# A change to a kernel

A Trainium2 kernel in raw Bass. Each change is traced through the code before it is run; then its result is given, and at the end why.

## The inputs

From the reference program:

~~~python
D_MODEL = 1024
BATCH = 1
SEQ = 512
DEPTH = 1
CTX_LEN = 256
GRID_W = 64
EPS = 1e-6
N_ATTN_HEADS = 8
ATTN_DH = 64
ATTN_DV = 2 * ATTN_DH
ATTN_QK_DIM = N_ATTN_HEADS * 2 * ATTN_DH
ATTN_V_DIM = N_ATTN_HEADS * ATTN_DV
ATTN_SCALE = ATTN_DH ** -0.5
ATTN_QBLOCK = 128
ROPE_THETA = 10000.0
ROPE_AXIS_DIM = ATTN_DH // 2
D_SSD = D_MODEL
SSD_HEADDIM = 64
SSD_HEADS = D_SSD // SSD_HEADDIM
SSD_GROUPS = 4
SSD_HPG = SSD_HEADS // SSD_GROUPS
SSD_STATE = 128
SSD_CONV_W = 3
SSD_CHUNK = 64
XBC_DIM = D_SSD + 2 * SSD_GROUPS * SSD_STATE
IN_SPLITS = (ATTN_QK_DIM, 2 * ATTN_QK_DIM, 2 * ATTN_QK_DIM + ATTN_V_DIM, 2 * ATTN_QK_DIM + ATTN_V_DIM + D_SSD, 2 * ATTN_QK_DIM + ATTN_V_DIM + D_SSD + XBC_DIM, 2 * ATTN_QK_DIM + ATTN_V_DIM + D_SSD + XBC_DIM + 2 * SSD_HEADS)
IN_COLS = IN_SPLITS[-1] + 2 * D_MODEL
N_EXPERTS = 64
EXPERT_FF = 256
SHARED_FF = 256
TOP_K = 8
N_EXPERT_GROUPS = 8
TOPK_GROUPS = 4
ROUTED_SCALE = 2.5
MOE_BLOCK = 128
DEPTH_2 = 2
HEAD_DIM = 64
def setup_inputs(seed=0):
    out = dict(first_inputs(seed))
    for name, value in second_inputs(seed + 1).items():
        if name != "x":
            out[name + "_2"] = value
    return out
def setup_inputs(seed=0):
    import zlib
    import numpy as np
    out = dict(_drawn_inputs(seed))
    spreads = {}
    factors = {'lam_k2': 2.92, 'd_skip': 2.817, 'conv_b_2': 4.95}
    for name, (base, spread) in spreads.items():
        noise = np.random.default_rng([zlib.crc32(name.encode()), seed]).standard_normal(out[name].shape)
        drawn = base * np.exp(spread * noise) if base else spread * noise
        out[name] = jnp.asarray(drawn.astype(out[name].dtype))
    for name, factor in factors.items():
        out[name] = (out[name] * factor).astype(out[name].dtype)
    return out
~~~

## The kernel

This version passes the check below. Parts that the changes do not touch are left out, as marked.

~~~python
import itertools
import numpy as np
import concourse.bass as bass
from concourse import mybir
from contextlib import ExitStack
F32 = mybir.dt.float32
ACT = mybir.ActivationFunctionType
ALU = mybir.AluOpType
AX = mybir.AxisListType.X
P = 128
D = 1024
KD = D // P
SEQ = 512
NT = SEQ // P
CTX = 256
NC = CTX // P
EPS = 1e-6
GW = 512
SLOTS = 2
F32R = mybir.dt.float32r
RAW_SLOTS, PART = 4, 2048
# ... lines 22 to 27 stand in the diff
        self.sem, self.n = sem, 0
    def __call__(self, eng, ins):
        self.n += 1
        ins.then_inc(self.sem, 1)
        eng.wait_ge(self.sem, self.n)
class Ring:
# ... lines 34 to 39 left out
class Chip:
    def __init__(self, nc, ctx, t):
# ... lines 42 to 45 left out
        self.ps = ctx.enter_context(nc.psum_tensor("banks", [P, 8, GW], F32))
# ... lines 47 to 56 left out
        self.ring = Ring(self.sb(ctx, "weights", [P, SLOTS, KD * GW]),
                         [self.sem(f"weights_landed{i}") for i in range(SLOTS)], self.sem("weights_used"))
        self.gate = self.sb(ctx, "gate_rows", [P, 2, D])
        self.split = SplitRing(self)
# ... lines 61 to 66 left out
    def sb(self, ctx, name, shape, dt=F32, lined=True):
        if lined and shape[0] == P and int(np.prod(shape[1:])) >= 2 * P:
            self.line_up(ctx)
        self.uid += 1
        start = (self.nc.sbuf_base + 31) // 32 * 32
        tensor = ctx.enter_context(self.nc.sbuf_tensor(f"{name}_{self.uid}", shape, dt))
        self.placed[id(tensor)] = (tensor, name, start, shape)
        return tensor
    def rounded(self, tensor):
        _, name, start, shape = self.placed[id(tensor)]
        self.uid += 1
        return self.nc.alloc_sbuf_tensor_at(f"{name}_r_{self.uid}", shape, F32R, offset=start)
    def over(self, tensor, name, shape, dt, skip=0):
# ... lines 80 to 84 left out
    def sem(self, name):
        self.uid += 1
        s = self.nc.alloc_semaphore(f"{name}_{self.uid}")
        self.sems.append(s)
        return s
# ... lines 90 to 104 left out
        for at, k, w, src in parts:
# ... lines 106 to 136 left out
        self.kept, self.settled, self.lent = None, False, None
# ... lines 138 to 150 left out
        self.lent = self.highs % 2
# ... lines 152 to 187 left out
    def high(self, c, act):
        if self.high_made:
            self.high_made = False
            return
        n = self.highs
        self.highs += 1
        act.wait_ge(self.landed[n % RAW_SLOTS], self.fill[n])
        if n in self.borrowed:
            act.wait_ge(self.used, self.borrowed[n][1])
        elif n - 2 in self.borrowed:
            act.wait_ge(self.used, n - 3)
        elif n >= 2:
            act.wait_ge(self.used, n - 1)
        z = self.sizes[n]
        c.nc.scalar.activation(self.pair(n)[0][:, 0:z], self.raw[n % RAW_SLOTS][:, 0:z], ACT.Copy).then_inc(self.high_ready, 1)
# ... lines 203 to 210 left out
        high, low = self.pair(n)
# ... lines 212 to 221 left out
def split_stage(c, pairs):
    nc = c.nc
    with ExitStack() as s:
        rounded = c.sem("values_rounded")
        block = s.enter_context(nc.Block())
        @block.scalar
        def _(act):
            for high, _, values in pairs:
                nc.scalar.activation(high, values, ACT.Copy).then_inc(rounded, 1)
        @block.vector
        def _(dve):
            for n, (high, low, values) in enumerate(pairs):
                dve.wait_ge(rounded, n + 1)
# ... lines 235 to 241 left out
        c.split.owed = 0
    c.nc.tensor.matmul(out, lhs[0], rhs[1], start=False, stop=False)
    return c.nc.tensor.matmul(out, lhs[1], rhs[0], start=False, stop=stop)
def warm(c, bank, n):
    for _ in range(n):
        c.nc.tensor.matmul(c.ps[:, bank, 0:P], c.ident[:], c.ident[:], start=True, stop=True)
# ... lines 248 to 264 left out
        at = (2 * k + v) * P
# ... lines 266 to 314 left out
DH = 64
# ... lines 316 to 318 left out
def dilated_attention(c, triples, pair, tiles):
    nc = c.nc
    J = len(triples)
    with ExitStack() as s:
# ... lines 323 to 382 left out
        def _(act):
            for i in range(J + 4):
                if i < J:
                    act.wait_ge(biased, i + 1)
                    nc.scalar.activation(pr[:, i % 3], pr[:, i % 3], ACT.Exp, bias=nm[:, i % 3:i % 3 + 1],
                                         scale=DH ** -0.5, accum_out=total[:, i % 3:i % 3 + 1]).then_inc(expd, 1)
# ... lines 389 to 427 left out
def project_heads(c, jobs, src, ahead=None, given=None, spare=(), scratch=None, pool_work=None, beside=None, tables=None, late=None, first=None, begun=None, opened=None):
    nc = c.nc
    ready = len(begun.pairs) if begun else 0
# ... lines 431 to 434 left out
    with ExitStack() as s:
# ... lines 436 to 510 left out
        def _(act):
# ... lines 512 to 515 left out
            for i, (job, w) in enumerate(works):
# ... lines 517 to 521 left out
                if w["rope"]:
                    if r >= 2:
                        act.wait_ge(roped, r - 1)
                    nc.scalar.activation(raw[:, r % 2, 0:n], bank, ACT.Copy, scale=w.get("scale", 1.0)).then_inc(rawed, 1)
                    r += 1
                else:
                    if w.get("shape"):
                        bank = w["shape"](bank)
                    nc.scalar.activation(w["out"], bank, ACT.Copy, scale=w.get("scale", 1.0)).then_inc(left, 1)
# ... lines 531 to 533 left out
        def _(dve):
# ... lines 535 to 552 left out
            for i, (job, w) in enumerate(works):
# ... lines 554 to 557 left out
                if w["rope"]:
# ... lines 559 to 562 left out
                    nc.vector.scalar_tensor_tensor(raw_low[:, 0:n], c.ps[0:w["m"], i % 4, 0:n], w.get("scale", 1.0), raw[:, r % 2, 0:n].bitcast(F32), ALU.mult, ALU.subtract).then_inc(lowed, 1)
# ... lines 564 to 571 left out
class Rows:
    def __init__(self, c, s, rs, mean=None):
        self.rs = rs
        self.mean = c.sb(s, "mean_square", [P, NT]) if mean is None else mean
        self.squared, self.lifted = c.sem("rows_squared"), c.sem("rows_lifted")
        self.rooted = c.sem("rows_rooted")
    def square(self, c, act, t, junk):
        c.nc.scalar.activation(junk, c.x[:, t], ACT.Square, scale=1.0 / 32, accum_out=self.mean[:, t:t + 1]).then_inc(self.squared, 1)
    def root(self, c, pool, t):
        at = slice(t, t + 1)
# ... lines 582 to 584 left out
        c.nc.gpsimd.tensor_tensor(self.rs[:, at], self.mean[:, at], c.half[:, 0:1], ALU.pow).then_inc(self.rooted, 1)
class Turn:
    def __init__(self, c, row, xg, rs, rooted, banks, high, low):
        self.row, self.xg, self.rs, self.rooted, self.banks, self.high, self.low = row, xg, rs, rooted, banks, high, low
        self.weighted, self.turned = c.sem("turn_weighted"), c.sem("turn_turned")
        self.highs, self.lows = c.sem("turn_high"), c.sem("turn_low")
    def weigh(self, c, dve, t):
        if t >= 2:
            dve.wait_ge(self.turned, 2 * (t - 1))
        if self.rooted:
            dve.wait_ge(self.rooted, t + 1)
        c.nc.vector.scalar_tensor_tensor(self.xg[:, t % 2], c.x[:, t], self.rs[:, t:t + 1], self.row, ALU.mult, ALU.mult).then_inc(self.weighted, 1)
    def turn(self, c, pe, t, settle=False):
        pe.wait_ge(self.weighted, t + 1)
# ... lines 599 to 614 left out
class Residual:
    def __init__(self, c, s, gain, ft):
        self.gain, self.ft = gain, ft
        self.mean = c.sb(s, "branch_mean", [P, NT])
        self.rs = c.sb(s, "branch_rstd", [P, NT])
        self.done, self.squared, self.lifted = c.sem("res_done"), c.sem("res_squared"), c.sem("res_lifted")
        self.rooted, self.fed, self.added = c.sem("res_rooted"), c.sem("res_fed"), c.sem("res_added")
# ... lines 622 to 632 left out
    def root(self, c, pool, t):
        at = slice(t, t + 1)
# ... lines 635 to 637 left out
        c.nc.gpsimd.tensor_tensor(self.rs[:, at], self.mean[:, at], c.half[:, 0:1], ALU.pow).then_inc(self.rooted, 1)
    def add(self, c, dve, t):
        dve.wait_ge(self.rooted, t + 1)
# ... lines 641 to 647 left out
        self.c, self.res, self.rows, self.turn = c, res, rows, turn
    def act(self, act):
        c, res, rows, turn = self.c, self.res, self.rows, self.turn
# ... lines 651 to 667 left out
        c, res, rows = self.c, self.res, self.rows
# ... lines 669 to 709 left out
        c, res, rows, turn = self.c, self.res, self.rows, self.turn
# ... lines 711 to 726 left out
        c, res, rows = self.c, self.res, self.rows
# ... lines 728 to 762 left out
class TurnPlain(Turn):
    def weigh(self, c, dve, t):
        if t >= 2:
            dve.wait_ge(self.turned, 2 * (t - 1))
        dve.wait_ge(self.rooted, t + 1)
# ... lines 768 to 770 left out
    def out_v(self, c, dve, t):
        dve.wait_ge(self.turned, 2 * t + 1)
        for k in range(4):
            to, frm = self.block(c, k, t)
            c.nc.vector.tensor_scalar(to, frm, c.scale2[:, k:k + 1], c.shift2[:, k:k + 1], ALU.mult, ALU.add)
    def out_a(self, c, act, t):
        act.wait_ge(self.turned, 2 * t + 2)
        for k in range(4, KD):
            to, frm = self.block(c, k, t)
# ... lines 780 to 782 left out
        c, res, rows, turn = self.c, self.res, self.rows, self.turn
# ... lines 784 to 812 left out
def final_product(c, pe, res, place, n):
    weights = []
# ... lines 815 to 818 left out
        high, low = weights[hf]
# ... lines 820 to 829 left out
def project_norm(c, w, groups, lhs, gain, scratch, rows_of, ahead, begun, rows_late=None):
# ... lines 831 to 833 left out
        rows, turn = rows_of(s, scratch[1])
# ... lines 835 to 872 left out
def ffn(c, l, big, src, gain, next_rows, ahead, early, store, opened, following):
    nc, t = c.nc, c.t
    w_up, w_down = t["w_up_2"][l], t["w_down_2"][l]
    with ExitStack() as s:
        gT = big.rearrange("p (k n) -> p k n", n=SEQ)
        ready = len(opened.pairs)
# ... lines 879 to 883 left out
        conv, bias = columns[:, 0:3], columns[:, 3]
# ... lines 885 to 904 left out
        own, first, second = (own_high, own_low), (src[0][:, 0:4], src[0][:, 4:8]), (src[1][:, 0:4], src[1][:, 4:8])
# ... lines 906 to 957 left out
        def _(act):
# ... lines 959 to 967 left out
            for f in range(KF + 1):
# ... lines 969 to 972 left out
                if f < KF:
                    for v in range(2):
# ... lines 975 to 978 left out
                        nc.scalar.activation(a[:, f % 2, v], c.ps[:, 2 * (f % 4) + v], ACT.Identity, scale=conv[:, 2, ch:ch + 1],
                                             bias=bias[:, ch:ch + 1]).then_inc(begun, 1)
# ... lines 981 to 1069 left out
class ForgetBeside:
# ... lines 1071 to 1076 left out
        self.ready, self.summed, self.parted = c.sem("forget_ready"), c.sem("forget_summed"), c.sem("forget_parted")
    def sp(self, sp):
# ... lines 1079 to 1082 left out
        sp.dma_start(self.bf[:], t["b_f_2"].unsqueeze(0).to_broadcast([P, B_HEADS])).then_inc(self.landed, 16)
        sp.dma_start(fx.pick[:], t["pick"]).then_inc(self.landed, 16)
    def pe(self, pe, i, left):
# ... lines 1086 to 1091 left out
        if i == 5:
            pe.wait_ge(self.ready, 5)
# ... lines 1094 to 1098 left out
    def act(self, act, i):
        c, fx = self.c, self.fx
        if i == 3:
            act.wait_ge(self.ready, 1)
            c.nc.scalar.activation(fx.e, fx.e, ACT.Exp, scale=-1.0).then_inc(self.ready, 1)
            act.wait_ge(self.ready, 2)
            c.nc.scalar.activation(fx.e, fx.e, ACT.Ln, bias=1.0).then_inc(self.ready, 1)
# ... lines 1106 to 1108 left out
    def dve(self, dve, i, left):
        c, fx, lf = self.c, self.fx, self.lf
        if i == 2:
# ... lines 1112 to 1116 left out
            c.nc.vector.scalar_tensor_tensor(fx.e, fx.z, -1.0, fx.z, ALU.mult, ALU.max).then_inc(self.ready, 1)
        if i == 4:
            dve.wait_ge(self.ready, 3)
            for n in (0, 2):
                c.nc.vector.scalar_tensor_tensor(lf[:, :, n * B_HEADS:(n + 1) * B_HEADS], fx.z, 0.0, fx.e, ALU.min, ALU.subtract).then_inc(self.ready, 1)
# ... lines 1122 to 1147 left out
        at = c.split.highs % 2
# ... lines 1149 to 1163 left out
def fox(c, t, room):
    nc = c.nc
    U = KD * NT
# ... lines 1167 to 1169 left out
    own = slice(0, DH), slice(DH, P)
# ... lines 1171 to 1281 left out
def block2(c, out, y_dram, acc):
    nc, t = c.nc, c.t
    gains = t["norm_gains_2"]
    def row(sp, dst, src, landed):
        sp.dma_start(dst, src.to_broadcast([P, D])).then_inc(landed, 16)
# ... lines 1287 to 1290 left out
    with ExitStack() as s2:
        kept = [c.over(acc, f"weight_part{i}", [P, PART], F32R, i * PART) for i in range(2)]
        kept += [c.sb(s2, f"weight_part{i}", [P, PART], F32R) for i in range(2, 4)]
        c.split.kept = kept if c.split.highs % 2 else kept[2:4] + kept[0:2]
        rows = c.sb(s2, "norm_rows", [P, 2, D])
# ... lines 1296 to 1298 left out
        rs, mean = c.shift2[:, 0:NT], c.scale2[:, 0:NT]
# ... lines 1300 to 1316 left out
        with ExitStack() as s:
            plain = c.sb(s, "oT_parts", [P, 2, KA, SEQ])
            rounded = c.rounded(plain)
# ... lines 1320 to 1322 left out
            with ExitStack() as sa:
# ... lines 1324 to 1354 left out
                for cc in range(4):
                    own = slice(cc * P, (cc + 1) * P)
# ... lines 1357 to 1437 left out
        c.split.kept = None
# ... lines 1439 to 1486 left out
SSD_H, SSD_G, SSD_P = 16, 4, 64
TC = NC + NT
# ... lines 1489 to 1530 left out
def front(c, h, hc, low, lowc, lam, cond, subln, ssd_gain, yT, xt, btok, bT, cT, taps, bias, loads, conv_first):
    nc, t = c.nc, c.t
    flat = lambda a: a[:].rearrange("p a b -> p (a b)")
    with ExitStack() as s:
# ... lines 1535 to 1549 left out
        rs = spare[:, 1648:1648 + TC]
# ... lines 1551 to 1556 left out
        silud = c.sem("cond_silu")
        halved = c.sem("half_set")
        summed, lifted, rooted = c.sem("fr_summed"), c.sem("fr_lifted"), c.sem("fr_rooted")
        scaled, turned = c.sem("fr_scaled"), c.sem("fr_turned")
        taken_v, taken_a = c.sem("fr_taken_v"), c.sem("fr_taken_a")
        done, rowed, columned, ready = c.sem("ada_done"), c.sem("ada_rows"), c.sem("ada_columns"), c.sem("ada_ready")
# ... lines 1563 to 1569 left out
        def place(i, z):
            to, tile = dst[i]
            return to[:, 4 * z:4 * z + 4, tile * P:(tile + 1) * P]
        @block.sync
        def _(sp):
# ... lines 1575 to 1587 left out
            sp.dma_start(lv, t["lambdas"].unsqueeze(0).to_broadcast([P, 4, 64])).then_inc(lambda_in, 16)
# ... lines 1589 to 1593 left out
        def _(pe):
# ... lines 1595 to 1611 left out
            def columns_of(i):
                pe.wait_ge(rowed, i + 1)
                if i >= 2:
                    pe.wait_ge(ready, i - 1)
# ... lines 1616 to 1618 left out
            pe.wait_ge(silud, 1)
# ... lines 1620 to 1636 left out
        def _(act):
            def square(i):
                if i:
                    act.wait_ge(summed, i)
                nc.scalar.activation(sq, src[i], ACT.Square, scale=1.0 / 32, accum_out=ss[:, i:i + 1]).then_inc(summed, 1)
# ... lines 1642 to 1644 left out
            def high(k):
                m = mcol[k // 4][:, :, k % 4]
                nc.scalar.activation(h[0][:, k], low[:, k], ACT.Identity, scale=m[:, 0, 0:1], bias=m[:, 1, 0:1]).then_inc(highs, 1)
                nc.scalar.activation(hc[0][:, k], lowc[:, k], ACT.Identity, scale=m[:, 0, 1:2], bias=m[:, 1, 1:2]).then_inc(highs, 1)
            act.wait_ge(columns_in, 16)
            nc.scalar.activation(cond[:], columns[:, COND:COND + 16].rearrange("p (k w) -> p k w", w=2), ACT.Silu).then_inc(silud, 1)
# ... lines 1651 to 1662 left out
            act.wait_ge(ready, 2)
# ... lines 1664 to 1668 left out
            act.wait_ge(ready, 4)
# ... lines 1670 to 1672 left out
        def _(pool):
            for n, (a, z) in enumerate(((0, 2), (2, NT), (NT, TC))):
# ... lines 1675 to 1678 left out
                nc.gpsimd.tensor_tensor(rs[:, a:z], ss[:, a:z], c.half[:, 0:z - a], ALU.pow).then_inc(rooted, 1)
        @block.vector
        def _(dve):
            L = lambda ins: c.vlink(dve, ins)
            def scale(i):
                dve.wait_ge(rooted, 1 + (i >= 2) + (i >= NT))
                if i >= 2:
                    dve.wait_ge(turned, 2 * i - 2)
                nc.vector.tensor_scalar(xs[:, i % 2], src[i], rs[:, i:i + 1], None, ALU.mult).then_inc(scaled, 1)
# ... lines 1688 to 1695 left out
            def column(i):
                kind, half = 1 - i % 2, i // 2
                m = mcol[half][:, i % 2]
                at = ADA_B + 8 * kind + 4 * half
                dve.wait_ge(columned, i + 1)
                b = columns[:, at:at + 4].unsqueeze(2).to_broadcast([P, 4, 2])
                ps = c.ps[:, 2 + i % 2, 0:8].rearrange("p (k w) -> p k w", w=2)
                if kind:
                    g = columns[:, PRE_MIX + 4 * half:PRE_MIX + 4 * half + 4].unsqueeze(2).to_broadcast([P, 4, 2])
                    L(nc.vector.tensor_tensor(m, ps, b, ALU.add))
                    nc.vector.scalar_tensor_tensor(m, m, 1.0, g, ALU.add, ALU.mult).then_inc(ready, 1)
                else:
                    nc.vector.tensor_tensor(m, ps, b, ALU.add).then_inc(ready, 1)
# ... lines 1709 to 1749 left out
            dve.wait_ge(ready, 2)
# ... lines 1751 to 1762 left out
            dve.wait_ge(ready, 4)
# ... lines 1764 to 1768 left out
def ssd(c, s0, w_in, h, hc, xt, yT, drow, first):
    nc, t = c.nc, c.t
    HG = SSD_H // SSD_G
    GP = HG * SSD_P
    bT = c.sb(s0, "B_T", [P, SSD_G, CTX + SEQ])
# ... lines 1774 to 1783 left out
    column = lambda n: plan_of_rows[:, P + n:P + n + 1]
    IS_LOW, MOVES, STAYS, OWN, ONE = 0, 1, 5, 9, 11
# ... lines 1786 to 1789 left out
    def z_step(pe, g, tile, k):
        if g not in z_weights:
            z_weights[g] = [a.rearrange("p (k n) -> p k n", n=GP) for a in c.split.take(pe)]
        at = (g * NT + tile) * GP
        return mm3(c, early_z[:, at:at + GP], [a[:, k, tile * P:(tile + 1) * P] for a in h], [a[:, k] for a in z_weights[g]], k == 0, k == KD - 1)
    with ExitStack() as s:
        btok = c.sb(s, "B_tokens", [P, TC, SSD_G * P], lined=False)
        with ExitStack() as b:
            taps = c.sb(b, "taps", [P, 3, 16])
            bias = c.sb(b, "conv_bias", [P, 16])
            arow = c.sb(b, "a_row", [P, 2 * SSD_H])
            dbias = c.sb(b, "dt_bias", [P, 2 * SSD_H])
            spare = c.rounded(hs[1])
            c.split.kept = [spare[:, n] for n in range(NT)]
            def loads(sp, landed):
                sp.dma_start(arow[:], t["a_log"].rearrange("a d h -> a (d h)").to_broadcast([P, 2 * SSD_H])).then_inc(landed, 16)
                sp.dma_start(dbias[:], t["dt_bias"].rearrange("a d h -> a (d h)").to_broadcast([P, 2 * SSD_H])).then_inc(landed, 16)
                sp.dma_start(tri[:], t["tri"].rearrange("a p n -> p a n")).then_inc(landed, 16)
                sp.dma_start(drow[:], t["d_skip"].to_broadcast([P, SSD_H])).then_inc(landed, 16)
                sp.dma_start(plan_of_rows[:], t["exponent"]).then_inc(landed, 16)
                return 5
            first(btok, bT, cT, taps, bias, loads, conv_tiles(w_in))
            conv_project(c, w_in, h, hc, xt, bT, cT, btok, taps, bias, yT[:].rearrange("p k n -> p (k n)"))
            xparts = c.rounded(c.x)[:].rearrange("p t d -> p (t d)")
            exponents = xparts[:, PART:2 * PART].rearrange("p (t h n) -> p t h n", t=NT, h=HG)
            building_r = xparts[:, PART:PART + SEQ]
            building = building_r.bitcast(F32)
            sums = bT[0:96, :, 0:P]
# ... lines 1818 to 1823 stand in the diff
                c.split.buffers(c, bb)
                first_z = c.split.highs + 1
                in_place = [c.rounded(c.ring.buf)[:].rearrange("p s n -> p (s n)")[:, n * PART:(n + 1) * PART] for n in range(RAW_SLOTS)]
                high_rooms = [xparts[:, 0:PART], c.rounded(c.gate)[:].rearrange("p t d -> p (t d)")]
                for n in range(SSD_G):
                    at = first_z + n
# ... lines 1830 to 1841 left out
                def _(pe):
                    w = c.split.take(pe)
                    for bank, parts, n in ((3, hc, CTX), (2, h, SEQ)):
                        for k in range(KD):
                            last = mm3(c, c.ps[0:2 * SSD_H, bank, 0:n], [a[:, k * 32:(k + 1) * 32] for a in w], [a[:, k] for a in parts], k == 0, k == KD - 1)
# ... lines 1847 to 1870 left out
                def _(act):
# ... lines 1872 to 1875 left out
                    for n, (bank, a, z1) in enumerate(((3, 0, CTX), (2, CTX, CTX + SEQ))):
                        act.wait_ge(across, n + 1)
                        nc.scalar.activation(raw[:, a:z1], c.ps[0:2 * SSD_H, bank, 0:z1 - a], ACT.Copy).then_inc(rawed, 1)
                    act.wait_ge(step, 2)
                    nc.scalar.activation(dt[:], dt[:], ACT.Exp, scale=-1.0).then_inc(step, 1)
                    act.wait_ge(step, 3)
                    nc.scalar.activation(dt[:], dt[:], ACT.Ln, bias=1.0).then_inc(step, 1)
# ... lines 1883 to 1890 left out
                def _(dve):
# ... lines 1892 to 1902 left out
                    nc.vector.tensor_tensor(da[:], dt[:], arow[:].unsqueeze(1).to_broadcast([P, TC, 32]), ALU.mult).then_inc(step, 1)
                    nc.vector.tensor_scalar(z[:], dt[:], TINY, None, ALU.max).then_inc(step, 1)
        c.split.kept = None
        units = [(tile, g) for pair in ((0, 2), (1, 3)) for tile in range(NT) for g in pair]
        heads4 = lambda a: a.rearrange("p (h q) -> p h q", q=SSD_P)
        def rows_of(i):
            tile, g = units[i]
            return xt[:, tile + NC, g * GP:(g + 1) * GP]
        with ExitStack() as b:
            wt = [ex[:, :, n:n + 16] for n in (16, 48)]
            xw = c.sb(b, "x_weighted", [P, 2, D], lined=False)
            weighted = [c.sem(f"st_weighted{i}") for i in range(2)]
            outer = c.sem("st_outer")
            wt_ready = c.sem("st_weights")
            kept = c.sem("st_kept")
            termed, rounded, split = c.sem("st_terms"), c.sem("st_terms_rounded"), c.sem("st_terms_split")
            z_half = c.sem("st_z_half")
            block = b.enter_context(nc.Block())
            plan = []
            for n in range(5):
                plan.append((0, n, max(n - 1, 0), max(n - 2, 0) if n else None))
                plan.append((1, (1, 0, 5, 4, 3)[n], (3, 3, 2, 1, 0)[n], (None, 3, 3, 2, 1)[n]))
            def weighs(i):
                d, ch, _, _ = plan[i]
                return xw[:, i % 2], xt[:, ch], wt[d][:, ch]
            @block.scalar
            def _(act):
# ... lines 1930 to 1967 stand in the diff
                        nc.gpsimd.tensor_copy(masks[:, ONES], c.ident[:])
            @block.tensor
            def _(pe):
                nc.tensor.matmul(c.ps[:, 7], pick, sums, start=True, stop=True).then_inc(termed, 1)
                left = z_steps[DT_Z + KD:]
                for i, (d, ch, _, _) in enumerate(plan):
                    if i:
                        for g, tile, k in left[ST_Z * (i - 1):ST_Z * i]:
                            if (g, tile, k) == (1, 2, 0):
                                pe.wait_ge(split, 1)
# ... lines 1978 to 1984 stand in the diff
                        last = nc.tensor.matmul(c.ps[:, 2 * (i % 2) + g // 2, (g % 2) * GP:(g % 2 + 1) * GP],
# ... lines 1986 to 1991 stand in the diff
                for d in range(2):
                    nc.vector.tensor_tensor(wt[d], dt[:, :, 16 * d:16 * d + 16], wt[d], ALU.mult).then_inc(wt_ready, 1)
                for i, (d, ch, to, frm) in enumerate(plan):
                    if i >= 2:
                        dve.wait_ge(kept, i - 1)
                    new = hs[d][:, to]
                    psum = c.ps[:, 2 * (i % 2):2 * (i % 2) + 2].rearrange("p b n -> p (b n)")
                    if frm is None:
                        dve.wait_ge(outer, i + 1)
                        nc.vector.tensor_copy(new, psum).then_inc(kept, 1)
                    else:
                        L(nc.vector.tensor_tensor(new.rearrange("p (h q) -> p h q", q=SSD_P), hs[d][:, frm].rearrange("p (h q) -> p h q", q=SSD_P),
# ... lines 2004 to 2022 stand in the diff
        skipped = c.sem("so_skip")
        mixed = c.sem("so_mixed")
        diag = c.sem("so_diagonal")
        ready = c.sem("so_ready")
        z_done = c.sem("so_z")
        silud = c.sem("so_silu")
        gated = c.sem("so_gated")
        squared = c.sem("so_squared")
        lifted = c.sem("so_lifted")
        rooted = c.sem("so_rooted")
        block = s.enter_context(nc.Block())
        U = len(units)
        late = [g >= 2 for _, g in units]
# ... lines 2036 to 2042 stand in the diff
                    if i >= 2:
                        pool.wait_ge(ready, i - 1)
                    nc.gpsimd.tensor_tensor(heads4(skip[i % 2]), heads4(rows_of(i)), drow[:, HG * g:HG * (g + 1)].unsqueeze(2).to_broadcast([P, HG, SSD_P]),
                                            ALU.mult).then_inc(skipped, 1)
                j = i - 2
                if j < 0:
                    continue
                at = slice(j, j + 1)
                pool.wait_ge(squared, j + 1)
# ... lines 2052 to 2057 stand in the diff
                if i < U:
# ... lines 2059 to 2078 stand in the diff
                                                start=True, stop=True)
                    last.then_inc(done, 1)
                if i:
                    j = i - 1
                    b = 4 * (j % 2)
                    pe.wait_ge(mixed, j + 1)
                    for hd in range(HG):
                        last = nc.tensor.matmul(c.ps[:, b, GP + hd * SSD_P:GP + (hd + 1) * SSD_P], E[:, j % 3, 0, hd],
                                                rows_of(j)[:, hd * SSD_P:(hd + 1) * SSD_P], start=True, stop=True)
                    last.then_inc(diag, 1)
                if i < U and late[i]:
                    if tile == 0:
                        w = [a.rearrange("p (k n) -> p k n", n=GP) for a in c.split.take(pe)]
                    pe.wait_ge(expd, i + 1)
                    for k in range(KD):
                        last = mm3(c, c.ps[:, 4 * (i % 2) + 1, 0:GP], [a[:, k, tok] for a in h], [a[:, k] for a in w], k == 0, k == KD - 1)
                    last.then_inc(z_done, 1)
            pe.wait_ge(ready, U - 1)
            warm(c, 3, 14)
        @block.scalar
        def _(act):
            def square(j):
                act.wait_ge(gated, j + 1)
# ... lines 2102 to 2111 stand in the diff
                act.wait_ge(decayed, i + 1)
                nc.scalar.activation(E[:, i % 3].rearrange("p d h n -> p (d h n)"), c.ps[:, b + 1:b + 3].rearrange("p b n -> p (b n)"), ACT.Exp).then_inc(expd, 1)
                if i >= 2:
                    square(i - 2)
                if i == 4:
                    c.split.high(c, act)
                if late[i]:
                    n = lates(i)
                    act.wait_ge(z_done, n + 1)
                    nc.scalar.activation(sz[n % 2], c.ps[:, b + 1, 0:GP], ACT.Silu).then_inc(silud, 1)
            square(U - 2)
            square(U - 1)
# ... lines 2124 to 2132 stand in the diff
                if i:
                    tile, g = units[j]
                    ch = tile + NC
                    dve.wait_ge(done, j + 1)
                    if j:
                        dve.wait_ge(ready, j)
                    for d in range(2):
                        last = nc.vector.tensor_tensor(heads4(off[:, d * GP:(d + 1) * GP]), heads4(c.ps[:, 4 * (j % 2) + 3, d * GP:(d + 1) * GP]),
                                                       ex[:, ch, 32 * d + HG * g:32 * d + HG * (g + 1)].unsqueeze(2).to_broadcast([P, HG, SSD_P]), ALU.mult)
                    L(last)
# ... lines 2143 to 2158 stand in the diff
                        gate = sz[lates(j) % 2]
                    else:
                        at = (g * NT + tile) * GP
                        gate = z_kept[:, at:at + GP]
# ... lines 2163 to 2170 stand in the diff
        g, d, side, part, hd = r // 32, r // 16 % 2, r // 8 % 2, r // 4 % 2, r % 4
        sign = 1.0 if (d == 0) == (side == 0) else -1.0
        sel[32 * d + 16 * d + 4 * g + hd, r] = sign
        if side:
            sel[64 + 16 * d + 4 * g + hd, r] = 1.0
        sel[r, P] = -float(part)
        for other in range(4):
            sel[r, P + 1 + other] = float(side == 0 and hd == other)
            sel[r, P + 5 + other] = float(side == 1 and hd == other)
# ... lines 2180 to 2183 left out
def z_tiles(w_in):
    GP = D // SSD_G
    return [[(KD, GP, cols(w_in, Z0 + g * GP, GP))] for g in range(SSD_G)]
def conv_tiles(w_in):
    return [[(KD, P, cols(w_in, XBC0 + n * P, P))] for n in range(16)]
def dt_tiles(w_in):
    return [[(KD, 2 * SSD_H, cols(w_in, DT0, 2 * SSD_H))]]
def conv_project(c, w_in, h, hc, xt, bT, cT, btok, taps, bias, scratch):
    nc = c.nc
    N = 16
    ALL = CTX + SEQ
    parts = lambda i: ((0, CTX), (CTX, ALL)) if i < 12 else ((CTX, ALL),)
    with ExitStack() as s:
# ... lines 2197 to 2202 left out
        silud = c.sem("cp_silu")
# ... lines 2204 to 2216 left out
        def _(pe):
            for i in range(N + 1):
# ... lines 2219 to 2226 left out
                if i and i - 1 < 12:
                    j = i - 1
                    pe.wait_ge(silud, j + 1)
# ... lines 2230 to 2240 left out
        def _(act):
            c.split.high(c, act)
            for i in range(N + 2):
                if i + 1 < N:
                    c.split.high(c, act)
                if i < N:
                    act.wait_ge(done, i + 1)
                    if i >= 2:
                        act.wait_ge(silud, i - 1)
# ... lines 2250 to 2256 left out
                    nc.scalar.activation(feature(i), ua[:, i % 2, a:], ACT.Silu).then_inc(silud, 1)
# ... lines 2258 to 2346 left out
def diff_units(c, hh, qT, qp, kh, kl, v, o_low, o_parts, lam, gcol, scratch, following, opened):
# ... lines 2348 to 2350 left out
    U = len(units)
    halves_of = slice(0, 64), slice(64, P)
    with ExitStack() as s:
# ... lines 2354 to 2374 left out
        lifted, rooted, scaled = c.sem("du_lifted"), c.sem("du_rooted"), c.sem("du_scaled")
# ... lines 2376 to 2389 left out
        def _(pool):
            def root(j):
# ... lines 2392 to 2396 left out
                nc.gpsimd.tensor_tensor(ss[:, at], ss[:, at], c.half[:, 0:1], ALU.pow).then_inc(rooted, 1)
# ... lines 2398 to 2400 left out
            def parts(i):
# ... lines 2402 to 2404 left out
                if i >= 6:
                    pool.wait_ge(rooted, i - 5)
# ... lines 2407 to 2481 left out
        def _(act):
            def take_out(m):
                act.wait_ge(out_turned, m + 1)
                nc.scalar.activation(place(o_low, m), c.ps[:, 7, 3 * P:4 * P], ACT.Copy, scale=gcol[:]).then_inc(out_full, 1)
# ... lines 2486 to 2488 left out
            for i in range(1, U + 6):
# ... lines 2490 to 2504 left out
                if 0 <= j < U:
# ... lines 2506 to 2510 left out
                    nc.scalar.activation(ob[:, j % 3], c.ps[:, 7, 2 * P:3 * P], ACT.Copy, scale=rl[:, j % 4, 0:1]).then_inc(boxed, 1)
                if j >= 3:
                    take_out(j - 3)
                if 0 <= j < U:
                    act.wait_ge(boxed, j + 1)
                    nc.scalar.activation(sq, ob[:, j % 3], ACT.Square, scale=P ** -0.5, accum_out=ss[:, j:j + 1]).then_inc(squared, 1)
# ... lines 2517 to 2521 left out
        def _(dve):
            L = lambda ins: c.vlink(dve, ins)
            for i in range(1, U + 5):
                e, k, m = i - 1, i - 2, i - 5
                if m >= 0:
                    dve.wait_ge(rooted, m + 1)
# ... lines 2528 to 2547 left out
def merge(c, w_in, h, yT, o_parts, cond, early, opened):
    nc, t = c.nc, c.t
    with ExitStack() as s:
        mT = c.sb(s, "mergedT", [P, KD, SEQ])
        x_back = c.sem("x_back")
        with ExitStack() as b:
# ... lines 2554 to 2561 left out
            rs = c.sb(b, "rstd", [P, NT])
# ... lines 2563 to 2568 left out
            gates = c.sem("mg_gates")
# ... lines 2570 to 2575 left out
            STEPS = 4 * KD
# ... lines 2577 to 2588 left out
            def _(pool):
                for j in range(STEPS):
                    if j == 2:
                        for i, kind in enumerate((2, 5)):
                            nc.gpsimd.dma_start(c.gate[:, i], t["b_ada"][:, kind * D:(kind + 1) * D].to_broadcast([P, D])).then_inc(bias_in, 16)
# ... lines 2594 to 2597 left out
                for i, name in enumerate(("g_post_mix", "g_post_ffn")):
                    nc.gpsimd.dma_start(stage[i], t[name].to_broadcast([P, D])).then_inc(post_in, 16)
# ... lines 2600 to 2603 left out
            def _(pe):
# ... lines 2605 to 2614 left out
                for i in range(KD):
                    b0 = 4 * (i % 2)
                    for pair in range(2):
# ... lines 2618 to 2637 left out
                        last.then_inc(gates if pair == 0 else done, 1)
# ... lines 2639 to 2652 left out
            def _(act):
# ... lines 2654 to 2657 left out
                for i in range(KD):
# ... lines 2659 to 2661 left out
                    act.wait_ge(gates, i + 1)
# ... lines 2663 to 2677 left out
            def _(dve):
# ... lines 2679 to 2710 left out
                plan = iter(range(STEPS))
# ... lines 2712 to 2750 left out
EXPERTS, TOP_K, GROUPS, TOP_GROUPS, EF = 64, 8, 8, 4, 256
# ... lines 2752 to 2754 left out
TABLE = MOST_BLOCKS + 8
# ... lines 2756 to 2765 left out
def experts(c, s, h_dram, table, y_dram, acc, early):
# ... lines 2767 to 2775 left out
    lent = c.sb(s, "lent", [P, 5632])
# ... lines 2777 to 2796 left out
    bias, small, iota = carve([E]), carve([64 + 8]), carve([TABLE])
# ... lines 2798 to 2804 left out
    at = used[0]
# ... lines 2806 to 2830 left out
        for v, (w, sem) in enumerate(((gate_w, gate_in), (up_w, up_in))):
# ... lines 2832 to 2834 left out
    def ahead(sp):
        for i, m in enumerate((0, 3, 4)):
            sp.dma_start(tri[:, i], t["tri"][m]).then_inc(landed, 16)
        sp.dma_start(bias, t["router_bias"].to_broadcast([P, E])).then_inc(landed, 16)
        sp.dma_start(pay, t["payload"]).then_inc(landed, 16)
        sp.dma_start(small, t["rank"].to_broadcast([P, 72])).then_inc(landed, 16)
        sp.dma_start(iota, t["blocks"].to_broadcast([P, TABLE])).then_inc(landed, 16)
# ... lines 2842 to 2851 left out
    tab = c.sb(s, "block_rows", [P, N, 4], I32)
# ... lines 2853 to 2861 left out
    kept, logits_turned, ranked = c.sem("ro_logits_kept"), c.sem("ro_logits_turned"), c.sem("ro_ranked")
# ... lines 2863 to 2865 left out
    sh_up, sh_silud, sh_gated, sh_down, evicted = (c.sem(f"sh_{n}") for n in ("up", "silu", "gated", "down", "evicted"))
# ... lines 2867 to 2871 left out
    up_done, silud, gated = c.sem("up_done"), c.sem("silued"), c.sem("gated")
# ... lines 2873 to 2879 left out
    with ExitStack() as sb:
# ... lines 2881 to 2885 left out
        def _(sp):
# ... lines 2887 to 2899 left out
            def weights(p, b):
# ... lines 2901 to 3290 left out
        def _(dve):
# ... lines 3292 to 3311 left out
            for tile in range(NT):
                other = gs[:, tile].unsqueeze(1).to_broadcast([P, GROUPS, GROUPS])
                own = gs[:, tile].unsqueeze(2).to_broadcast([P, GROUPS, GROUPS])
# ... lines 3315 to 3434 left out
def combine_norm(c, y_dram, acc, turn, rows, load_row, ahead, room):
    nc = c.nc
    HALF = TOP_K // 2
    with ExitStack() as s:
# ... lines 3439 to 3441 left out
        rs = c.sb(s, "ffn_rstd", [P, NT])
# ... lines 3443 to 3445 left out
        squared, lifted, rooted = c.sem("co_squared"), c.sem("co_lifted"), c.sem("co_rooted")
# ... lines 3447 to 3622 left out
~~~

## The check

Each version is built for the chip and then run in the instruction-level simulator with its race detector on. The run must end, and the outputs must be finite and agree with the reference within bounds. A version can fail by a data race, a semaphore race, a deadlock, NaN or inf, wrong values, a read of memory that it has not written, or a refusal by the build. The simulator fills memory that was never written with NaN and refuses most reads of bytes that still belong to an earlier tile.

## Change 1, to the kernel above

~~~diff
--- before.py
+++ after.py
@@ -22,6 +22,7 @@
 LINE = 256
 EXPONENT_COLUMNS = P + 16
 DT_Z, ST_Z = 16, 6
+POOL_HEADS = 10
 TINY = 1.2e-38
 class Link:
     def __init__(self, sem):
@@ -1818,6 +1819,7 @@
             terms_r = c.rounded(bT)[:, :, P:2 * P]
             terms = terms_r.bitcast(F32)
             masks = c.rounded(tri)
+            own = c.rounded(bT)[:, :, 0:2 * P]
             with ExitStack() as bb:
                 z = c.sb(bb, "z", [P, TC, 2 * SSD_H])
                 raw = c.sb(bb, "dt_raw", [2 * SSD_H, CTX + SEQ])
@@ -1930,38 +1932,44 @@
                 def silu(n):
                     nc.scalar.activation(z_kept[:, n * GW:(n + 1) * GW], c.ps[:, 4 + n], ACT.Silu)
                 act.wait_ge(wt_ready, 2)
-                for i in range(1, len(plan), 2):
+                for i in range(len(plan)):
                     if i >= 2:
                         act.wait_ge(outer, i - 1)
                     to, rows, weights = weighs(i)
-                    for hd in range(SSD_H):
+                    for hd in range(POOL_HEADS, SSD_H):
                         at = slice(hd * SSD_P, (hd + 1) * SSD_P)
                         last = nc.scalar.activation(to[:, at], rows[:, at], ACT.Copy, scale=weights[:, hd:hd + 1])
                     last.then_inc(weighted[1], 1)
-                    if i == 1:
+                    if i == 0:
                         act.wait_ge(termed, 1)
                         nc.scalar.activation(building_r, c.ps[:, 7], ACT.Copy).then_inc(rounded, 1)
-                    if i == 5:
+                    if i == 3:
                         act.wait_ge(split, 1)
                         for hd in range(HG):
                             nc.scalar.activation(exponents[:, :, hd], terms, ACT.Identity, scale=column(MOVES + hd), bias=column(STAYS + hd))
-                act.wait_ge(z_half, 1)
-                act.wait_ge(weighted[0], 2)
-                silu(0)
-                silu(1)
-                c.split.high(c, act)
+                    if i == 4:
+                        for d in range(2):
+                            nc.scalar.activation(own[:, :, d * P:(d + 1) * P], terms, ACT.Identity, scale=column(OWN + d), bias=column(ONE + d))
+                    if i == 6:
+                        act.wait_ge(z_half, 1)
+                        act.wait_ge(weighted[0], 4)
+                        silu(0)
+                        silu(1)
+                    if i == 7:
+                        c.split.high(c, act)
                 act.wait_ge(z_half, 2)
                 silu(2)
                 silu(3)
             @block.gpsimd
             def _(pool):
                 pool.wait_ge(wt_ready, 2)
-                for i in range(0, len(plan), 2):
+                for i in range(len(plan)):
                     if i >= 2:
                         pool.wait_ge(outer, i - 1)
                     to, rows, weights = weighs(i)
-                    nc.gpsimd.tensor_tensor(to.rearrange("p (h q) -> p h q", q=SSD_P), rows.rearrange("p (h q) -> p h q", q=SSD_P),
-                                            weights.unsqueeze(2).to_broadcast([P, SSD_H, SSD_P]), ALU.mult).then_inc(weighted[0], 1)
+                    n = POOL_HEADS
+                    nc.gpsimd.tensor_tensor(heads4(to[:, 0:n * SSD_P]), heads4(rows[:, 0:n * SSD_P]), weights[:, 0:n].unsqueeze(2).to_broadcast([P, n, SSD_P]),
+                                            ALU.mult).then_inc(weighted[0], 1)
                     if i == 2:
                         nc.gpsimd.tensor_scalar(masks[:, GT], tri[:, GT], NEG, None, ALU.mult)
                         nc.gpsimd.tensor_scalar(masks[:, GE], tri[:, LT], NEG, None, ALU.mult)
@@ -1978,7 +1986,8 @@
                             last = z_step(pe, g, tile, k)
                             if k == KD - 1 and tile == NT - 1:
                                 last.then_inc(z_half, 1)
-                    pe.wait_ge(weighted[i % 2], i // 2 + 1)
+                    for made in weighted:
+                        pe.wait_ge(made, i + 1)
                     if i >= 2:
                         pe.wait_ge(kept, i - 1)
                     for g in range(SSD_G):
@@ -1986,6 +1995,8 @@
                                                 btok[:, ch, g * P:(g + 1) * P], xw[:, i % 2, g * GP:(g + 1) * GP], start=True, stop=True)
                     last.then_inc(outer, 1)
                 assert len(left) <= ST_Z * (len(plan) - 1)
+                pe.wait_ge(kept, len(plan) - 1)
+                warm(c, 0, 12)
             @block.vector
             def _(dve):
                 L = lambda ins: c.vlink(dve, ins)
@@ -2004,19 +2015,17 @@
                                                   ex[:, ch, 64 + 16 * d:80 + 16 * d].unsqueeze(2).to_broadcast([P, SSD_H, SSD_P]), ALU.mult))
                         dve.wait_ge(outer, i + 1)
                         nc.vector.tensor_tensor(new, new, psum, ALU.add).then_inc(kept, 1)
-                    if i == 2:
+                    if i == 1:
                         dve.wait_ge(rounded, 1)
                         nc.vector.scalar_tensor_tensor(terms_r, building.rearrange("p (t n) -> p t n", n=P), column(IS_LOW),
                                                        c.ps[:, 7].rearrange("p (t n) -> p t n", n=P), ALU.mult, ALU.add).then_inc(split, 1)
     with ExitStack() as s:
         E = c.sb(s, "decays_of_pairs", [P, 3, 2, HG, P])
-        own = c.sb(s, "exponent_weights", [P, 2, NT, P], F32R)
+        gates = c.sb(s, "silu_and_skip", [P, 4, GP])
         off = c.sb(s, "from_states", [P, 2 * GP])
         rs = c.sb(s, "z_rstd", [P, SSD_G * NT])
-        lent = [bT[:, i, 0:CTX] for i in range(SSD_G)]
-        sz, skip = lent[0:2], lent[2:4]
+        sz, skip = [gates[:, n] for n in (0, 1)], [gates[:, n] for n in (2, 3)]
         sq = c.sb(s, "squares", [P, GP])
-        built = c.sem("so_exponents_built")
         decayed = c.sem("so_exponents")
         done = c.sem("so_products")
         expd = c.sem("so_exp")
@@ -2036,7 +2045,6 @@
         lates = lambda i: sum(late[0:i])
         @block.gpsimd
         def _(pool):
-            pool.wait_ge(built, 1)
             for i in range(U + 2):
                 if i < U:
                     tile, g = units[i]
@@ -2052,6 +2060,8 @@
                 nc.gpsimd.tensor_scalar(rs[:, at], rs[:, at], EPS, None, ALU.add).then_inc(lifted, 1)
                 pool.wait_ge(lifted, j + 1)
                 nc.gpsimd.tensor_tensor(rs[:, at], rs[:, at], c.half[:, 0:1], ALU.pow).then_inc(rooted, 1)
+                pool.wait_ge(rooted, j + 1)
+                nc.gpsimd.tensor_scalar(rows_of(j), rows_of(j), rs[:, at], None, ALU.mult)
         @block.tensor
         def _(pe):
             for i in range(U + 1):
@@ -2059,20 +2069,18 @@
                     tile, g = units[i]
                     b = 4 * (i % 2)
                     block_rows = slice(32 * g, 32 * g + 32)
-                    if i >= 2:
-                        pe.wait_ge(ready, i - 1)
-                        if lates(i - 1):
-                            pe.wait_ge(silud, lates(i - 1))
+                    if i >= 2 and lates(i - 1):
+                        pe.wait_ge(silud, lates(i - 1))
                     tok = slice(tile * P, (tile + 1) * P)
                     for d, m in ((0, GT), (1, GE)):
                         nc.tensor.matmul(c.ps[:, b + 1 + d].rearrange("p (h n) -> p h n", n=P), masks[:, ONES], masks[:, m:m + 1].to_broadcast([P, HG, P]),
                                          start=True, stop=False)
-                    if i == 0:
-                        pe.wait_ge(built, 1)
                     for d in range(2):
-                        last = nc.tensor.matmul(c.ps[:, b + 1 + d], own[block_rows, d, tile], exponents[block_rows, tile].rearrange("p h n -> p (h n)"),
+                        last = nc.tensor.matmul(c.ps[:, b + 1 + d], own[block_rows, tile, d * P:(d + 1) * P], exponents[block_rows, tile].rearrange("p h n -> p (h n)"),
                                                 start=False, stop=True)
                     last.then_inc(decayed, 1)
+                    if i >= 2:
+                        pe.wait_ge(ready, i - 1)
                     nc.tensor.matmul(c.ps[:, b, 0:P], bT[:, g, CTX + tile * P:CTX + (tile + 1) * P], cT[:, g, tok], start=True, stop=True)
                     for d in range(2):
                         last = nc.tensor.matmul(c.ps[:, b + 3, d * GP:(d + 1) * GP], cT[:, g, tok], hs[d][:, tile, g * GP:(g + 1) * GP],
@@ -2102,10 +2110,6 @@
                 if j:
                     act.wait_ge(squared, j)
                 nc.scalar.activation(sq[:], rows_of(j), ACT.Square, scale=1.0 / 16, accum_out=rs[:, j:j + 1]).then_inc(squared, 1)
-            for d in range(2):
-                last = nc.scalar.activation(own[:, d], terms, ACT.Identity, scale=column(OWN + d), bias=column(ONE + d))
-            last.then_inc(built, 1)
-            act.wait_ge(built, 1)
             for i in range(U):
                 tile, g = units[i]
                 b = 4 * (i % 2)
@@ -2124,9 +2128,6 @@
         @block.vector
         def _(dve):
             L = lambda ins: c.vlink(dve, ins)
-            def norm(j):
-                dve.wait_ge(rooted, j + 1)
-                nc.vector.tensor_scalar(rows_of(j), rows_of(j), rs[:, j:j + 1], None, ALU.mult)
             c.split.low(c, dve)
             for i in range(U + 1):
                 j = i - 1
@@ -2143,16 +2144,14 @@
                     L(nc.vector.tensor_tensor(off[:, 0:GP], off[:, 0:GP], off[:, GP:], ALU.add))
                     dve.wait_ge(skipped, j + 1)
                     L(nc.vector.tensor_tensor(off[:, 0:GP], off[:, 0:GP], skip[j % 2], ALU.add))
+                    dve.wait_ge(diag, j + 1)
+                    nc.vector.tensor_tensor(rows_of(j), off[:, 0:GP], c.ps[:, 4 * (j % 2), GP:2 * GP], ALU.add).then_inc(ready, 1)
                 if i < U:
                     dve.wait_ge(expd, i + 1)
                     L(nc.vector.tensor_tensor(E[:, i % 3, 0], E[:, i % 3, 0], E[:, i % 3, 1], ALU.add))
                     dve.wait_ge(done, i + 1)
                     nc.vector.tensor_tensor(E[:, i % 3, 0], E[:, i % 3, 0], c.ps[:, 4 * (i % 2), 0:P].unsqueeze(1).to_broadcast([P, HG, P]), ALU.mult).then_inc(mixed, 1)
-                if i >= 4:
-                    norm(i - 4)
                 if i:
-                    dve.wait_ge(diag, j + 1)
-                    nc.vector.tensor_tensor(rows_of(j), off[:, 0:GP], c.ps[:, 4 * (j % 2), GP:2 * GP], ALU.add).then_inc(ready, 1)
                     dve.wait_ge(ready, j + 1)
                     if late[j]:
                         dve.wait_ge(silud, lates(j) + 1)
@@ -2163,8 +2162,6 @@
                     nc.vector.tensor_tensor(rows_of(j), rows_of(j), gate, ALU.mult).then_inc(gated, 1)
                 if i == 5:
                     c.split.low(c, dve)
-            for j in range(U - 3, U):
-                norm(j)
 def exponent_rows():
     sel = np.zeros((P, EXPONENT_COLUMNS), np.float32)
     for r in range(P):
~~~

### Trace

1. Hunks in order.
- `POOL_HEADS = 10` is added.
- `own` becomes a float32r view of `bT[:, :, 0:2 * P]`.
- ACT and Pool both weigh every plan item: heads 10..15 on ACT, heads 0..9 on Pool.
- `building_r` moves to ACT i=0 and `exponents` to i=3. The `own` build goes to i=4, silu(0) and silu(1) to i=6, `split.high` to i=7.
- PE waits on both `weighted` semaphores at i+1, and a `warm` on bank 0 ends its stream.
- The DVE `split` step moves to i=1.
- In the output stage, `gates` replaces the old `own` allocation and `sz`/`skip` move into it. `built` goes.
- Pool takes the norm multiply. PE moves `ready` behind the decay matmuls. DVE moves the row add and `ready` ahead of the mixing.

2. Shapes. `bT` is [128, 4, 768], so `own` is [128, 4, 256]. `terms` is [128, 4, 128], and `own[:, :, d * P:(d + 1) * P]` matches it. PE reads `own[block_rows, tile, d*P:(d+1)*P]`, 32 rows by 128, starting at partition 32g; the middle dimension has 4 entries for 4 tiles. The view is F32R, as the old tensor was, and ACT writes it with rounding. The later reader of B takes `bT[:, g, CTX + ...]`, which starts at column 256, so it misses `own`.

3. Does `own` overwrite live bytes? The d=0 write covers `sums` (columns 0:128), which PE reads in its first matmul, `.then_inc(termed, 1)`; ACT waited for `termed` at i=0. The d=1 write covers `terms`. DVE's write of `terms_r` is ordered by `act.wait_ge(split, 1)` at i=3, before both reads. The exponents at i=3 and the d=0 call read `terms` earlier on the same ACT queue. The d=1 call is element for element in place. This is write after read on one engine, with no semaphore between. The Trainium skill, in its PSUM page, calls the ScalarE queue strict FIFO; its stale case on VectorE concerns a read after a write, and no such pair exists here, since neither call reads what the other wrote. The order of reads before a later write therefore rests on FIFO streaming. It stays as a small residual risk.

4. Weighing loop. Trip i=0: ACT writes `xw[:, 0]` columns 640..1023 and Pool writes 0..639, each incrementing its own semaphore to 1. PE waits for both at 1, then its 4 matmuls raise `outer` to 1. Trip i=2 on either writer waits for `outer` at 1, so slot 0 is free. Trip i=9 waits for `outer` at 8, meaning items 0..7 have been read, and slot 1 was last read by item 7. Each semaphore has one incrementing engine. `weights[:, 0:10]` broadcast over 64 gives [128, 10, 64], equal to `heads4(to[:, 0:640])`. `heads4` is defined before this block.

5. Can the moved `termed`/`rounded`/`split` chain lock? PE issues the `termed` matmul first. ACT i=0 copies bank 7 and raises `rounded`. DVE i=1 waits for `outer` at 2 and then `rounded`. `outer` at 2 needs ACT's weighing of i=1, which comes before ACT's `split` wait at i=3. PE items 0 and 1 need neither. The list `left` holds 64 - 24 = 40 steps. Step (1,2,0) is number 48, so index 24, reached at PE i=5, which waits for `split`. Before that the z steps write banks 5 and 6 only, so bank 7 has no collision with them. `building` shares bytes with `exponents`; the DVE read finishes before `split`, hence before the i=3 writes.

6. Silu at i=6. z for g=0 ends at step 31, index 7, PE i=2, so `z_half` reaches 1 early; banks 4 and 5 are then complete. The changed wait is `weighted[0], 4`. The definition of `z_kept` is left out. A place over the two context tiles of `xt` would explain the number: those are read by items 0, 1, 2, 3, of which Pool formerly made two and now makes four. ACT's own items 0..3 are behind `outer` at 5. The count agrees with the new split in either case. z for g=1 ends at index 39, PE i=7, ahead of that trip's weighted wait, so the final `z_half` 2 is reachable.

7. `split.high` at i=7. It may wait for `landed` and `used`. By then ACT has raised `weighted[1]` to 8, so PE can finish trip 7, and with it all 40 z steps, without more from ACT. The increments of `used` are in left-out lines. Every z step is reachable by then, and PE takes g=1 at index 8, trip 2.

8. `warm(c, 0, 12)` after `kept` at 9. There is one `kept` increment per item, so items 0..8 are evacuated. Item 8 used banks 0 and 1, while item 9, possibly still being read by DVE, uses 2 and 3. Bank 0 is free.

9. Space: old `own` was 2·4·128·4 = 4096 bytes per partition; `gates` is 4·256·4 = 4096. Both meet the line-up condition. Nothing grows. `sz` is written by silu and `skip` by Pool before either is read.

10. PE without `ready` ahead of the decays. At i, PE overwrites banks b+1 and b+2 of unit i-2. Is the exp read of unit i-2 over? In trip i-1 PE waited for `mixed` at i-1, and that DVE step waited for `expd` at i-1. For a late unit, silu reads bank b+1; `silud` at lates(i-1) counts units 0..i-2, so it is covered. Banks b and b+3 are written only after `ready` at i-1. `E[:, i % 3]` was last read by the diagonal of unit i-3, issued in PE trip i-2, before `decayed` i+1. Matmuls complete in program order by the skill's TensorE page.

11. DVE reorder, trip i with j=i-1. It needs `diag` at j+1, from PE trip i. That needs `ready` at i-1 (raised in DVE trip i-1) and `mixed` at i (also trip i-1). At i=1: PE needs no `ready`, and `mixed` 1 came in DVE trip 0. At i=16: PE skips the first part, waits for `mixed` 16 and gives `diag` 16. No cycle. The next write of `off` waits for `ready` at j. The gate multiply waits for `ready` at j+1, so its input has landed.

12. Pool norm. `rows_of(j)` was squared by ACT; Pool waited for `squared` at j+1. The gated write and PE's diagonal read lie behind that. `rs` is read after `pool.wait_ge(rooted, j + 1)`. Operands are SBUF fp32, and each core stays in its partitions. Pool in trip i first issues skip i, then root i-2, whose square needs only `skipped` at i-1, so no cycle. Trips reach 17, covering j=15. DVE no longer touches a finished unit.

13. Does anything still need `built`? `own` and `exponents` are now written in the previous block, which hands `z_kept`, `hs` and masks over its end in the same manner. The removed waits and the increment go together.

14. Weighing up: every moved wait has its increment, bank reuse holds, and space is unchanged. The riskiest new access is ACT's in-place d=1 write over `terms`; `act.wait_ge(split, 1)` orders it after DVE's write, and the residual risk of step 3 stays. The forecast is a pass.

Verdict before the run: it passes the check (chance of passing: 83 in 100).

### Result

The version passed the check. It also gave the right result on a Trainium2 chip.

## Why change 1 passed

A near version failed with a data race:

~~~text
PsumBankConflict: PSUM bank conflict (core 0): PE WRITE(banks) and the earlier DVE READ(banks) both use PSUM bank 0, partitions 0-31, and nothing orders them: the earlier instruction is DVE instruction #190 and engine PE is only synchronized with DVE instructions through #185.
Prior Instruction I-2960 : DVE TensorTensor wait:S[so_diagonal_132]>=1 out=[dt.float32@x_ssd_39_set+2048:[[6144, 128], [1, 256]]] in=[dt.float32@from_states_123_set:[[512, 128], [1, 256]], dt.float32@banks_set+256:[[4096, 128], [1, 256]]] op=AluOpType.add  update:S[so_ready_133]++1
[cut]
~~~

From that version to this one:

~~~diff
--- before.py
+++ after.py
@@ -2080,7 +2080,7 @@
                                                 start=False, stop=True)
                     last.then_inc(decayed, 1)
-                    nc.tensor.matmul(c.ps[:, b, 0:P], bT[:, g, CTX + tile * P:CTX + (tile + 1) * P], cT[:, g, tok], start=True, stop=True)
                     if i >= 2:
                         pe.wait_ge(ready, i - 1)
+                    nc.tensor.matmul(c.ps[:, b, 0:P], bT[:, g, CTX + tile * P:CTX + (tile + 1) * P], cT[:, g, tok], start=True, stop=True)
                     for d in range(2):
                         last = nc.tensor.matmul(c.ps[:, b + 3, d * GP:(d + 1) * GP], cT[:, g, tok], hs[d][:, tile, g * GP:(g + 1) * GP],
~~~

The easiest place to break was the reuse of bank b = 4 * (i % 2) in the output stage. The change lets the decay matmuls of unit i, in banks b+1 and b+2, run before the wait for `ready` at i-1. Bank b is still being read for unit i-2 by DVE's row add, whose input is `c.ps[:, 4 * (j % 2), GP:2 * GP]` and which then increments `ready`. The line that holds is `pe.wait_ge(ready, i - 1)`, placed before the matmul into `c.ps[:, b, 0:P]`.

The near version issues that matmul first. At i=2 it writes bank 0 with only the order gained through `mixed` at 1, whose increment comes before unit 0's row add in DVE's stream. The message names that add: it waits for `so_diagonal` at 1, reads `banks_set+256`, increments `so_ready`, and is DVE #190, while PE is ordered only through #185. That is unit 0. The columns are disjoint (0 to 127 against 256 to 511), but the bank is shared.

The deciding rule is in the message and in the Trainium skill's PSUM page: two engines on one bank and quadrant must be ordered, whatever the addresses. The decay banks are safe earlier because `mixed` follows `expd`, and the `silud` wait covers late units.

The trace in hindsight. The forecast was right. Step 10 decided it: "Banks b and b+3 are written only after `ready` at i-1" is the order that the near version breaks. Step 11 shows that the earlier row add makes no cycle.



Step 6 rested partly on a guess about `z_kept`, whose definition is left out. Step 7 rested on unseen increments of `used`. The pass settles both for the checker. Step 14 ranked the in-place `own` write over `terms` as the riskiest access; the near run shows that bank b was the tighter place. The simulator pass also clears the write-after-read doubt of step 3 for the checker. The correct chip run agrees, but does not prove the order.

To carry over. When a wait is moved later past some matmuls, list for each matmul it passes the PSUM bank written and the last read of that whole bank by another engine, disjoint columns included. Then find the wait that still orders the two.
